# GLA chunk phase on the Vector engine: ordering of the intra-chunk score and chunk-state evacuations

A Trainium2 kernel in raw Bass, reviewed for correctness before it was run.

## The reference

~~~python
import jax
import jax.numpy as jnp
from jax import lax
import numpy as np
D_MODEL = 1024
BATCH = 1
SEQ = 1024
DEPTH = 2
CTX_LEN = 256
GRID_W = 64
NA_HEADS = 4
NA_HEAD_DIM = 64
NA_WIN_R = 8
NA_WIN_C = 16
WA_HEADS = 4
WA_KV_HEADS = 2
WA_HEAD_DIM = 64
WA_WINDOW = 128
WA_BLOCK = 128
GLA_HEADS = 4
GLA_DK = 64
GLA_DV = 128
GLA_GATE_RANK = 16
GLA_GATE_TAU = 16.0
GLA_CHUNK = 64
NA_WIDTH = NA_HEADS * NA_HEAD_DIM
WA_Q_WIDTH = WA_HEADS * WA_HEAD_DIM
WA_KV_WIDTH = WA_KV_HEADS * WA_HEAD_DIM
GLA_QK_WIDTH = GLA_HEADS * GLA_DK
GLA_V_WIDTH = GLA_HEADS * GLA_DV
MIX_WIDTH = NA_WIDTH + WA_Q_WIDTH + GLA_V_WIDTH
IN_WIDTH = 3 * NA_WIDTH + WA_Q_WIDTH + 2 * WA_KV_WIDTH + 2 * GLA_QK_WIDTH + 2 * GLA_V_WIDTH + 2 * GLA_GATE_RANK
FF_DIM = 2816
FF_CONV = 3
ROPE_THETA = 10000.0
EPS = 1e-6
kernel_name = 'hybrid_na_swa_gla_dit_trunk'
def rms_norm(x, g):
    xf = x.astype(jnp.float32)
    y = xf * lax.rsqrt(jnp.mean(xf * xf, axis=-1, keepdims=True) + EPS)
    return (y * g.astype(jnp.float32)).astype(x.dtype)
def modulate(x, g, shift, scale):
    return rms_norm(x, g) * (1 + scale) + shift
def split_heads(a, n_heads):
    return a.reshape(a.shape[0], a.shape[1], n_heads, a.shape[2] // n_heads)
def in_split_points():
    widths = (NA_WIDTH, NA_WIDTH, NA_WIDTH, WA_Q_WIDTH, WA_KV_WIDTH, WA_KV_WIDTH,
              GLA_QK_WIDTH, GLA_QK_WIDTH, GLA_V_WIDTH, GLA_V_WIDTH, GLA_GATE_RANK)
    points, acc = [], 0
    for w in widths:
        acc += w
        points.append(acc)
    return points
def mixer_inputs(h, w_in, gate_w, gate_b):
    (na_q, na_k, na_v, wa_q, wa_k, wa_v, g_q, g_k, g_v, g_out, lr_f, lr_b) = jnp.split(
        h @ w_in, in_split_points(), axis=-1)
    def log_decay(lr, d):
        logit = (lr @ gate_w[d] + gate_b[d]).astype(jnp.float32)
        return split_heads(jax.nn.log_sigmoid(logit) / GLA_GATE_TAU, GLA_HEADS)
    return dict(
        na_q=split_heads(na_q, NA_HEADS), na_k=split_heads(na_k, NA_HEADS), na_v=split_heads(na_v, NA_HEADS),
        wa_q=split_heads(wa_q, WA_HEADS), wa_k=split_heads(wa_k, WA_KV_HEADS), wa_v=split_heads(wa_v, WA_KV_HEADS),
        g_q=split_heads(g_q, GLA_HEADS) * GLA_DK ** -0.5, g_k=split_heads(g_k, GLA_HEADS),
        g_v=split_heads(g_v, GLA_HEADS), g_out=g_out,
        la_f=log_decay(lr_f, 0), la_b=log_decay(lr_b, 1))
def axial_rope(n_tokens, head_dim):
    t = jnp.arange(n_tokens)
    row = (t // GRID_W).astype(jnp.float32)
    col = (t % GRID_W).astype(jnp.float32)
    n_freq = head_dim // 4
    inv = ROPE_THETA ** (-jnp.arange(n_freq, dtype=jnp.float32) / n_freq)
    ang = jnp.concatenate([row[:, None] * inv, col[:, None] * inv], axis=-1)
    return jnp.cos(ang), jnp.sin(ang)
def apply_rope(x, cos, sin):
    x1, x2 = jnp.split(x.astype(jnp.float32), 2, axis=-1)
    c, s = cos[:, None, :], sin[:, None, :]
    return jnp.concatenate([x1 * c - x2 * s, x1 * s + x2 * c], axis=-1).astype(x.dtype)
def context_attention(q, k, v, sink=None):
    B, L, H, Dh = q.shape
    Lk, Hkv = k.shape[1], k.shape[2]
    G = H // Hkv
    qg = q.reshape(B, L, Hkv, G, Dh)
    s = jnp.einsum('bqkgd,blkd->bkgql', qg, k).astype(jnp.float32) * Dh ** -0.5
    if sink is not None:
        s_sink = jnp.broadcast_to(sink.astype(jnp.float32).reshape(1, Hkv, G, 1, 1), s.shape[:-1] + (1,))
        s = jnp.concatenate([s, s_sink], axis=-1)
    p = jax.nn.softmax(s, axis=-1)[..., :Lk].astype(v.dtype)
    return jnp.einsum('bkgql,blkd->bqkgd', p, v).reshape(B, L, H, Dh)
def neighbourhood_attention(q, k, v, k_ctx, v_ctx, rpb):
    B, S, H, Dh = q.shape
    rows = S // GRID_W
    win_r = min(NA_WIN_R, rows)
    scale = Dh ** -0.5
    qg = q.reshape(B, rows, GRID_W, H, Dh)
    kg = k.reshape(B, rows, GRID_W, H, Dh)
    vg = v.reshape(B, rows, GRID_W, H, Dh)
    col = jnp.arange(GRID_W)
    col_start = jnp.clip(col - NA_WIN_C // 2, 0, GRID_W - NA_WIN_C)
    col_idx = col_start[:, None] + jnp.arange(NA_WIN_C)[None, :]
    col_off = col_idx - col[:, None] + (NA_WIN_C - 1)
    n_nb = win_r * NA_WIN_C
    def one_row(r):
        rs = jnp.clip(r - win_r // 2, 0, rows - win_r)
        kn = lax.dynamic_slice_in_dim(kg, rs, win_r, axis=1)[:, :, col_idx]
        vn = lax.dynamic_slice_in_dim(vg, rs, win_r, axis=1)[:, :, col_idx]
        qr = lax.dynamic_index_in_dim(qg, r, axis=1, keepdims=False)
        row_off = rs + jnp.arange(win_r) - r + (NA_WIN_R - 1)
        bias = rpb[:, row_off][:, :, col_off].transpose(0, 2, 1, 3).astype(jnp.float32)
        s_nb = jnp.einsum('bqhd,brqjhd->bhqrj', qr, kn).astype(jnp.float32) * scale + bias[None]
        s_ctx = jnp.einsum('bqhd,blhd->bhql', qr, k_ctx).astype(jnp.float32) * scale
        s = jnp.concatenate([s_nb.reshape(B, H, GRID_W, n_nb), s_ctx], axis=-1)
        p = jax.nn.softmax(s, axis=-1).astype(v.dtype)
        p_nb = p[..., :n_nb].reshape(B, H, GRID_W, win_r, NA_WIN_C)
        return (jnp.einsum('bhqrj,brqjhd->bqhd', p_nb, vn)
                + jnp.einsum('bhql,blhd->bqhd', p[..., n_nb:], v_ctx))
    out = lax.map(one_row, jnp.arange(rows))
    return out.transpose(1, 0, 2, 3, 4).reshape(B, S, H, Dh)
def window_attention(q, k, v, k_ctx, v_ctx, sink):
    B, S, H, Dh = q.shape
    Hkv = k.shape[2]
    G = H // Hkv
    nb = S // WA_BLOCK
    n_loc = 3 * WA_BLOCK
    L = k_ctx.shape[1]
    scale = Dh ** -0.5
    def band(a):
        ap = jnp.pad(a, ((0, 0), (WA_BLOCK, WA_BLOCK), (0, 0), (0, 0))).reshape(B, nb + 2, WA_BLOCK, Hkv, Dh)
        return jnp.concatenate([ap[:, :-2], ap[:, 1:-1], ap[:, 2:]], axis=2)
    kb, vb = band(k), band(v)
    qb = q.reshape(B, nb, WA_BLOCK, Hkv, G, Dh)
    s_loc = jnp.einsum('bnqkgd,bnskd->bnkgqs', qb, kb).astype(jnp.float32) * scale
    q_pos = jnp.arange(nb)[:, None] * WA_BLOCK + jnp.arange(WA_BLOCK)[None, :]
    k_pos = jnp.arange(nb)[:, None] * WA_BLOCK - WA_BLOCK + jnp.arange(n_loc)[None, :]
    valid = ((jnp.abs(q_pos[:, :, None] - k_pos[:, None, :]) <= WA_WINDOW)
             & (k_pos[:, None, :] >= 0) & (k_pos[:, None, :] < S))
    s_loc = jnp.where(valid[None, :, None, None], s_loc, -jnp.inf)
    s_ctx = jnp.einsum('bnqkgd,blkd->bnkgql', qb, k_ctx).astype(jnp.float32) * scale
    s_sink = jnp.broadcast_to(sink.astype(jnp.float32).reshape(1, 1, Hkv, G, 1, 1), s_loc.shape[:-1] + (1,))
    p = jax.nn.softmax(jnp.concatenate([s_loc, s_ctx, s_sink], axis=-1), axis=-1).astype(v.dtype)
    o = (jnp.einsum('bnkgqs,bnskd->bnqkgd', p[..., :n_loc], vb)
         + jnp.einsum('bnkgql,blkd->bnqkgd', p[..., n_loc:n_loc + L], v_ctx))
    return o.reshape(B, S, H, Dh)
def gla_chunk_scan(q, k, v, log_a, state0):
    B, T, H, Dk = q.shape
    Dv = v.shape[-1]
    n = T // GLA_CHUNK
    def to_chunks(a):
        return a.astype(jnp.float32).reshape(B, n, GLA_CHUNK, H, a.shape[-1]).transpose(1, 0, 3, 2, 4)
    lower_tri = jnp.tril(jnp.ones((GLA_CHUNK, GLA_CHUNK), dtype=bool))[:, :, None]
    def step(state, inp):
        qc, kc, vc, gc = inp
        b = jnp.cumsum(gc, axis=2)
        b_last = b[:, :, -1:, :]
        o_inter = jnp.einsum('bhck,bhkv->bhcv', qc * jnp.exp(b), state)
        rel = jnp.exp(jnp.where(lower_tri, b[:, :, :, None, :] - b[:, :, None, :, :], -jnp.inf))
        att = jnp.einsum('bhtk,bhsk,bhtsk->bhts', qc, kc, rel)
        o_intra = jnp.einsum('bhts,bhsv->bhtv', att, vc)
        new_state = (jnp.exp(b_last[:, :, 0, :])[..., None] * state
                     + jnp.einsum('bhsk,bhsv->bhkv', kc * jnp.exp(b_last - b), vc))
        return new_state, o_inter + o_intra
    state, o = lax.scan(step, state0, (to_chunks(q), to_chunks(k), to_chunks(v), to_chunks(log_a)))
    o = o.transpose(1, 0, 3, 2, 4).reshape(B, T, H, Dv)
    return o.astype(v.dtype), state
def gla_final_state(k, v, log_a):
    b = jnp.cumsum(log_a.astype(jnp.float32), axis=1)
    w = jnp.exp(b[:, -1:] - b)
    return jnp.einsum('bthk,bthv->bhkv', k.astype(jnp.float32) * w, v.astype(jnp.float32))
def bidirectional_gla(q, k, v, la_f, la_b, q_c, k_c, v_c, la_f_c, la_b_c, need_ctx_out):
    B = k_c.shape[0]
    zero = jnp.zeros((B, GLA_HEADS, GLA_DK, GLA_DV), jnp.float32)
    rev = lambda a: jnp.flip(a, axis=1)
    if need_ctx_out:
        oc_f, s_f = gla_chunk_scan(q_c, k_c, v_c, la_f_c, zero)
        oc_b, s_b = gla_chunk_scan(rev(q_c), rev(k_c), rev(v_c), rev(la_b_c), zero)
        o_ctx = oc_f + rev(oc_b)
    else:
        s_f = gla_final_state(k_c, v_c, la_f_c)
        s_b = gla_final_state(rev(k_c), rev(v_c), rev(la_b_c))
        o_ctx = None
    o_f, _ = gla_chunk_scan(q, k, v, la_f, s_f)
    o_b, _ = gla_chunk_scan(rev(q), rev(k), rev(v), rev(la_b), s_b)
    return o_f + rev(o_b), o_ctx
def merge_groups(o_na, o_wa, o_gla, g_out, gla_norm_g, w_out):
    B, T = o_na.shape[:2]
    o_gla = rms_norm(o_gla, gla_norm_g).reshape(B, T, GLA_V_WIDTH) * jax.nn.silu(g_out)
    y = jnp.concatenate([o_na.reshape(B, T, NA_WIDTH), o_wa.reshape(B, T, WA_Q_WIDTH), o_gla], axis=-1)
    return y @ w_out
def conv_ffn(h, w_up, conv_w, conv_b, w_down):
    value, gate = jnp.split(h @ w_up, 2, axis=-1)
    gate = lax.conv_general_dilated(
        gate, conv_w[:, None, :].astype(gate.dtype), window_strides=(1,),
        padding=((FF_CONV // 2, FF_CONV // 2),), dimension_numbers=('NWC', 'WIO', 'NWC'),
        feature_group_count=FF_DIM) + conv_b
    return (jax.nn.gelu(gate, approximate=False) * value) @ w_down
def setup_inputs(seed: int = 0) -> dict:
    key = jax.random.key(seed)
    ks = jax.random.split(key, 20)
    def nrm(k, shape, scale):
        return jax.random.normal(k, shape, jnp.float32) * scale
    return {
        'x': nrm(ks[0], (BATCH, SEQ, D_MODEL), 1.0),
        'c': nrm(ks[1], (BATCH, D_MODEL), 1.0),
        'ctx': nrm(ks[2], (BATCH, CTX_LEN, D_MODEL), 1.0),
        'c_ctx': nrm(ks[3], (D_MODEL,), 1.0),
        'w_mod': nrm(ks[4], (DEPTH, D_MODEL, 6 * D_MODEL), 0.5 * D_MODEL ** -0.5),
        'b_mod': nrm(ks[5], (DEPTH, 6 * D_MODEL), 0.02),
        'norm1_g': 1.0 + nrm(ks[6], (DEPTH, D_MODEL), 0.05),
        'norm2_g': 1.0 + nrm(ks[7], (DEPTH, D_MODEL), 0.05),
        'w_in': nrm(ks[8], (DEPTH, D_MODEL, IN_WIDTH), D_MODEL ** -0.5),
        'na_rpb': nrm(ks[9], (DEPTH, NA_HEADS, 2 * NA_WIN_R - 1, 2 * NA_WIN_C - 1), 0.1),
        'wa_sink': nrm(ks[10], (DEPTH, WA_HEADS), 0.5),
        'gla_gate_w': nrm(ks[11], (DEPTH, 2, GLA_GATE_RANK, GLA_QK_WIDTH), GLA_GATE_RANK ** -0.5),
        'gla_gate_b': nrm(ks[12], (DEPTH, 2, GLA_QK_WIDTH), 0.1),
        'gla_norm_g': 1.0 + nrm(ks[13], (DEPTH, GLA_DV), 0.05),
        'w_out': nrm(ks[14], (DEPTH, MIX_WIDTH, D_MODEL), MIX_WIDTH ** -0.5),
        'ffn_w_up': nrm(ks[15], (DEPTH, D_MODEL, 2 * FF_DIM), D_MODEL ** -0.5),
        'ffn_conv_w': nrm(ks[16], (DEPTH, FF_CONV, FF_DIM), FF_CONV ** -0.5),
        'ffn_conv_b': nrm(ks[17], (DEPTH, FF_DIM), 0.02),
        'ffn_w_down': nrm(ks[18], (DEPTH, FF_DIM, D_MODEL), FF_DIM ** -0.5),
        'final_norm_g': 1.0 + nrm(ks[19], (D_MODEL,), 0.05),
    }
def reference(x, c, ctx, c_ctx, w_mod, b_mod, norm1_g, norm2_g, w_in, na_rpb, wa_sink,
              gla_gate_w, gla_gate_b, gla_norm_g, w_out, ffn_w_up, ffn_conv_w, ffn_conv_b,
              ffn_w_down, final_norm_g):
    S = x.shape[1]
    cos, sin = axial_rope(S, WA_HEAD_DIM)
    xc = ctx
    silu_c = jax.nn.silu(c)
    silu_cc = jax.nn.silu(c_ctx)
    for i in range(DEPTH):
        last = i == DEPTH - 1
        sh1, sc1, gt1, sh2, sc2, gt2 = jnp.split((silu_c @ w_mod[i] + b_mod[i])[:, None, :], 6, axis=-1)
        csh1, csc1, cgt1, csh2, csc2, cgt2 = jnp.split(silu_cc @ w_mod[i] + b_mod[i], 6, axis=-1)
        lat = mixer_inputs(modulate(x, norm1_g[i], sh1, sc1), w_in[i], gla_gate_w[i], gla_gate_b[i])
        cx = mixer_inputs(modulate(xc, norm1_g[i], csh1, csc1), w_in[i], gla_gate_w[i], gla_gate_b[i])
        o_na = neighbourhood_attention(lat['na_q'], lat['na_k'], lat['na_v'], cx['na_k'], cx['na_v'], na_rpb[i])
        o_wa = window_attention(apply_rope(lat['wa_q'], cos, sin), apply_rope(lat['wa_k'], cos, sin),
                                lat['wa_v'], cx['wa_k'], cx['wa_v'], wa_sink[i])
        o_gla, oc_gla = bidirectional_gla(lat['g_q'], lat['g_k'], lat['g_v'], lat['la_f'], lat['la_b'],
                                          cx['g_q'], cx['g_k'], cx['g_v'], cx['la_f'], cx['la_b'],
                                          not last)
        x = x + gt1 * merge_groups(o_na, o_wa, o_gla, lat['g_out'], gla_norm_g[i], w_out[i])
        x = x + gt2 * conv_ffn(modulate(x, norm2_g[i], sh2, sc2), ffn_w_up[i], ffn_conv_w[i], ffn_conv_b[i], ffn_w_down[i])
        if not last:
            oc_na = context_attention(cx['na_q'], cx['na_k'], cx['na_v'])
            oc_wa = context_attention(cx['wa_q'], cx['wa_k'], cx['wa_v'], wa_sink[i])
            xc = xc + cgt1 * merge_groups(oc_na, oc_wa, oc_gla, cx['g_out'], gla_norm_g[i], w_out[i])
            xc = xc + cgt2 * conv_ffn(modulate(xc, norm2_g[i], csh2, csc2), ffn_w_up[i], ffn_conv_w[i],
                                      ffn_conv_b[i], ffn_w_down[i])
    return rms_norm(x, final_norm_g)
_drawn_inputs = setup_inputs
def setup_inputs(seed=0):
    import zlib
    import numpy as np
    out = dict(_drawn_inputs(seed))
    spreads = {}
    factors = {'norm1_g': 2.794,
     'na_rpb': 8.0,
     'wa_sink': 64.0,
     'gla_gate_b': 6.297,
     'gla_norm_g': 5.349,
     'ffn_conv_b': 8.0,
     'norm2_g': 4.789}
    for name, (base, spread) in spreads.items():
        noise = np.random.default_rng([zlib.crc32(name.encode()), seed]).standard_normal(out[name].shape)
        drawn = base * np.exp(spread * noise) if base else spread * noise
        out[name] = jnp.asarray(drawn.astype(out[name].dtype))
    for name, factor in factors.items():
        out[name] = (out[name] * factor).astype(out[name].dtype)
    return out
~~~

## The kernel before

This version deadlocked:

~~~text
DeadlockException: Deadlock detected!
simulate(): machine quiescent with 48 timeline(s) still parked — deadlock:
  core 0 I-12146: parked on SemWait { wait: SyncWait { sync_type: semaphore, id: 158, ant_name: Some("bank1_20"), wait_mode: sem_ge_reg, wait_value: None, wait_reg: Some("DVE_tmp_12143") }, receive_overhead_ns: 7 }
  core 0 I-12147: parked on DeviceAcquire { device: Engine { engine: DVE, component: WAIT_STAGE }, role: OTHER, parts: DeviceParts { mask: 65535, mode: 0 } }
  core 0 I-12148: parked on DeviceAcquire { device: Engine { engine: DVE, component: WAIT_STAGE }, role: OTHER, parts: DeviceParts { mask: 65535, mode: 0 } }
  core 0 I-12149: parked on DeviceAcquire { device: Engine { engine: DVE, component: WAIT_STAGE }, role: OTHER, parts: DeviceParts { mask: 65535, mode: 0 } }
  core 0 I-12151: parked on DeviceAcquire { device: Engine { engine: DVE, component: WAIT_STAGE }, role: OTHER, parts: DeviceParts { mask: 65535, mode: 0 } }
  core 0 I-12152: parked on DeviceAcquire { device: Engine { engine: DVE, component: WAIT_STAGE }, role: OTHER, parts: DeviceParts { mask: 65535, mode: 0 } }
  core 0 I-12153: parked on DeviceAcquire { device: Engine { engine: DVE, component: WAIT_STAGE }, role: OTHER, parts: DeviceParts { mask: 65535, mode: 0 } }
  core 0 I-12154: parked on DeviceAcquire { device: Engine { engine: DVE, component: WAIT_STAGE }, role: OTHER, parts: DeviceParts { mask: 65535, mode: 0 } }
[cut]
~~~

Parts that the change does not touch are left out, as marked.

~~~python
from contextlib import ExitStack
import concourse.bass as bass
from concourse import mybir
F32 = mybir.dt.float32
F32R = mybir.dt.float32r
ALU = mybir.AluOpType
ACT = mybir.ActivationFunctionType
AX = mybir.AxisListType.X
P = 128
D = 1024
KT = D // P
DEPTH = 2
SEQ = 1024
CTX = 256
T = SEQ + CTX
NTOK = T // P
FF = 2816
NFF = FF // P
EPS = 1e-6
TAU = 16.0
HEADS = 4
CHUNK = 64
NCH = T // CHUNK
NCH_LAT = SEQ // CHUNK
NA_K, WA_K, G_K, LR, NA_Q, WA_Q, G_Q, G_OUT, NFM = 0, 2, 3, 5, 6, 8, 10, 12, 16
NA_V, WA_V, G_V, NTM = 0, 256, 384, 896
HALF = NTM // 2
MASKED = -1e30
CLAMP = 80.0 * TAU
DBG = False
# ... lines 31 to 34 left out
def build(nc, io, out):
    ctx = ExitStack()
    with ctx:
        def sb(name, shape, dt=F32):
            return ctx.enter_context(nc.sbuf_tensor(name, shape, dt))
        def shared(*specs):
            with ExitStack() as s:
                return [s.enter_context(nc.sbuf_tensor(n, shp, dt)) for n, shp, dt in specs]
        RUNS = [r for l in range(DEPTH)
# ... lines 44 to 46 left out
        def sem(name):
            if name not in sems:
                run = name.split("_")[0]
                if run in RUNS:
                    bank = banks[RUNS.index(run) % 2]
                    used = sum(1 for k in sems if k.split("_")[0] == run)
                    if used == len(bank):
                        bank.append(ctx.enter_context(nc.semaphore(f"bank{RUNS.index(run) % 2}_{used}")))
                    sems[name] = bank[used]
                else:
                    sems[name] = ctx.enter_context(nc.semaphore(name))
            return sems[name]
        proj_fm = nc.dram_tensor("proj_fm", (NFM * P, T), F32, kind="Internal").ap()
        proj_tm = nc.dram_tensor("proj_tm", (NTOK, P, NTM), F32, kind="Internal").ap()
        mix_fm = nc.dram_tensor("mix_fm", (KT, P, T), F32, kind=("ExternalOutput" if DBG else "Internal")).ap()
# ... lines 62 to 75 left out
        h_hi = dense.enter_context(nc.sbuf_tensor("h_hi", [P, KT, T], F32R))
        h_lo = dense.enter_context(nc.sbuf_tensor("h_lo", [P, KT, T], F32R))
# ... lines 78 to 99 left out
        (qd, kd, v_g, gw, gb, lr, t1, t2, b, xr, eq, ek, qp, kp, qpp, kT, att_f, att_b, U, S, oT, mask_f,
         mask_b, smask, c_ref, b_last, dif, d_last, d_ref, d_lr) = shared(
            ("qd", [P, 2, T], F32), ("kd", [P, 2, T], F32), ("v_g", [P, 2, NTOK, P], F32),
            ("gw", [32, 2, P], F32), ("gb", [P, 2, 1], F32), ("lr", [32, T], F32),
# ... lines 104 to 108 left out
            ("smask", [P, T], F32), ("c_ref", [P, NCH], F32), ("b_last", [P, NCH], F32),
            ("dif", [P, NCH], F32), ("d_last", [P, NCH], F32), ("d_ref", [P, NCH], F32), ("d_lr", [P, NCH], F32))
        (oT2, gsq, gvar, g_gate, gy) = shared(
            ("oT2_pad", [P, 1], F32), ("gsq", [P, 2, T], F32), ("gvar", [P, HEADS, T], F32),
            ("g_gate", [P, HEADS, T], F32), ("gy", [P, 2, T], F32)) if False else (None,) * 5
        ps = ctx.enter_context(nc.psum_tensor("ps", [P, 8, 512], F32))
# ... lines 115 to 125 left out
        NU = DEPTH * 12
# ... lines 127 to 345 left out
        KW = (5, 3)
        PIECES = ([(512, 256, 384), (0, 0, 256)], [(512, 0, 384)])
# ... lines 348 to 558 left out
                    if nl:
                        pieces += [(col, w0 * P + off, cnt) for col, off, cnt in PIECES[kind]]
                    for col, k0, cnt in pieces:
                        o = flat[:, 1024 * p + col:1024 * p + col + cnt]
                        pe.matmul(o, lhs, k_hi[:, kh, bass.ds(k0, cnt)], start=True, stop=False)
                        mm = pe.matmul(o, lhs, k_lo[:, kh, bass.ds(k0, cnt)], start=False, stop=True)
                    mm.then_inc(sem(s + "s_done"), 1)
                def turn_and_sum(h):
                    p = h % 2
                    unit = n * HEADS + h
                    ntile = nl // P + 2
                    pe.wait_ge(sem(s + "p_ready"), unit + 1)
                    for t in range(ntile):
                        mm = pe.transpose(ps[:, 4 + t // 4, (t % 4) * P:(t % 4 + 1) * P], Pm[:, p, t * P:(t + 1) * P], ident[:])
                    mm.then_inc(sem(s + "turned"), 1)
                    pe.wait_ge(sem(s + "turned"), unit + 1)
                    pe.sem_inc(sem(s + "p_free"), 1)
                    pe.sem_inc(sem(s + "s_free"), 1)
                    pe.wait_ge(sem(s + "pt_a"), unit + 1)
                    if ntile > 4:
                        pe.wait_ge(sem(s + "pt_b"), unit + 1)
                    if h == 0:
                        pe.wait_ge(sem(s + "o_norm"), n) if not isinstance(n, int) or n > 0 else None
                    vc = (h if kind == 0 else h // 2) * 64
                    for t in range(ntile):
                        kt = (w0 + t) if t < nl // P else SEQ // P + t - nl // P
                        mm = pe.matmul(ps[:, 6, h * 64:(h + 1) * 64], PT[:, p, t * P:(t + 1) * P],
                                       v_att[:, bass.ds(kt, 1), vc:vc + 64].rearrange("p o d -> p (o d)"),
                                       start=(t == 0), stop=(t == ntile - 1))
                    if h == HEADS - 1:
                        mm.then_inc(sem(s + "o_done"), 1)
                scores(0)
                scores(1)
                for h in range(HEADS):
                    turn_and_sum(h)
                    if h + 2 < HEADS:
                        scores(h + 2)
                pe.sem_inc(sem(s + "qb_free"), 1)
                pe.wait_ge(sem(s + "o_norm"), n + 1)
                if not isinstance(n, int) or n > 0:
                    pe.wait_ge(sem(s + "o_staged"), n)
                for g in range(2):
                    mm = pe.transpose(ps[:, 7, g * P:(g + 1) * P], o_att[:, u, g * P:(g + 1) * P], ident[:])
                mm.then_inc(sem(s + "o_turned"), 1)
            att_each(pe, l, kind, body)
        def gla_sp(sp, l):
            s = f"g{l}_"
            sp.dma_start(lr[:], proj_fm[LR * P:LR * P + 32, :]).then_inc(sem(s + "lr_in"), 16)
            sp.dma_start(smask[:], io["smask"]).then_inc(sem(s + "lr_in"), 16)
            sp.dma_start(mask_f[:], io["tri"][0]).then_inc(sem(s + "lr_in"), 16)
            sp.dma_start(mask_b[:], io["tri"][1]).then_inc(sem(s + "lr_in"), 16)
            with sp.Fori(0, 2) as i:
                for u in range(2):
                    h = i * 2 + u
                    sp.wait_ge(sem(s + "in_free"), h + 1)
                    for dup in range(2):
                        half = slice(64 * dup, 64 * dup + 64)
                        for dst, base in ((qd, G_Q), (kd, G_K)):
                            sp.dma_start(dst[half, u, :], proj_fm[bass.ds(h * 64 + base * P, 64), :]).then_inc(sem(f"{s}in{u}"), 16)
                    sp.dma_start(v_g[:, u], proj_tm[:, :, bass.ds(h * P + G_V, P)].rearrange("j p c -> p j c")).then_inc(sem(f"{s}in{u}"), 16)
                    sp.dma_start(gw[:, u:u + 1, :], io["gate_w"][l, bass.ts(h, 1)].rearrange("o r c -> r o c")).then_inc(sem(f"{s}in{u}"), 16)
                    sp.dma_start(gb[:, u:u + 1, :], io["gate_b"][l, bass.ts(h, 1)].rearrange("o p c -> p o c")).then_inc(sem(f"{s}in{u}"), 16)
        GIN = 16 * 7
        def gla_act(act, l):
            s = f"g{l}_"
            to = T if l == 0 else SEQ
            act.wait_ge(sem(s + "lr_in"), 64)
            with act.Fori(0, 2) as i:
                for u in range(2):
                    h = i * 2 + u
                    act.wait_ge(sem(s + "logit"), h + 1)
                    act.activation(t1[:], flat[:, 0:T], ACT.Abs, bias=gb[:, u, :]).then_inc(sem(s + "act_a"), 1)
                    act.wait_ge(sem(s + "act_a"), h * 3 + 1)
                    act.activation(t1[:], t1[:], ACT.Exp, scale=-1.0).then_inc(sem(s + "act_a"), 1)
                    act.wait_ge(sem(s + "act_a"), h * 3 + 2)
                    act.activation(t1[:], t1[:], ACT.Ln, bias=1.0).then_inc(sem(s + "act_a"), 1)
                    act.wait_ge(sem(s + "x"), h + 1)
                    act.activation(eq[:], xr[:], ACT.Exp, scale=1.0 / TAU).then_inc(sem(s + "eq"), 1)
                    act.activation(ek[:], xr[:], ACT.Exp, scale=-1.0 / TAU).then_inc(sem(s + "ek"), 1)
                    act.activation(d_last[:], b_last[:], ACT.Exp, scale=1.0 / TAU)
                    act.activation(d_ref[:], c_ref[:], ACT.Exp, scale=1.0 / TAU)
                    act.activation(d_lr[:], dif[:], ACT.Exp, scale=1.0 / TAU).then_inc(sem(s + "decay"), 1)
                    for r, n in enumerate((4, 4, 2)):
                        act.wait_ge(sem(s + "kt"), h * 3 + r + 1)
                        act.copy(kT[:, 4 * r:4 * r + n, :], ps[:, 5, 0:n * P].rearrange("p (j c) -> p j c", c=P))\
                           .then_inc(sem(s + "kt_out"), 1)
                    act.wait_ge(sem(s + "o"), h + 1)
                    act.copy(oT[:, bass.ts(h, 1), 0:to], flat[:, 0:to].unsqueeze(1)).then_inc(sem(s + "o_out"), 1)
        def gla_pe(pe, l):
            s = f"g{l}_"
            no = (T if l == 0 else SEQ) // P
            pe.sem_inc(sem(s + "in_free"), 2)
            pe.wait_ge(sem(s + "lr_in"), 64)
            pe.wait_ge(sem(s + "zeroed"), 2)
            with pe.Fori(0, 2) as i:
                for u in range(2):
                    h = i * 2 + u
                    pe.wait_ge(sem(f"{s}in{u}"), i * GIN + GIN)
                    pe.wait_ge(sem(s + "o_out"), h + 1)
                    for c, n in chunks(T):
                        mm = pe.matmul(flat[:, c:c + n], gw[:, u, :], lr[:, c:c + n], start=True, stop=True)
                    mm.then_inc(sem(s + "logit"), 1)
                    pe.wait_ge(sem(s + "kp"), h + 1)
                    for r, n in enumerate((4, 4, 2)):
                        pe.wait_ge(sem(s + "kt_out"), h * 3 + r + 1)
                        for j in range(n):
                            t = 4 * r + j
                            mm = pe.transpose(ps[:, 5, j * P:(j + 1) * P], kp[:, t * P:(t + 1) * P], ident[:])
                        mm.then_inc(sem(s + "kt"), 1)
                    pe.wait_ge(sem(s + "qp"), h + 1)
                    for r, n in enumerate((4, 4, 2)):
                        pe.wait_ge(sem(s + "att_out"), h * 3 + r + 1)
                        pe.wait_ge(sem(s + "kt_out"), h * 3 + r + 2)
                        pe.wait_ge(sem(s + "u_out"), h * 3 + r + 1)
                        for j in range(n):
                            t = 4 * r + j
                            pe.matmul(ps[:, 3, j * P:(j + 1) * P], kT[0:64, t, :], v_g[0:64, u, t, :], start=True, stop=True)
                            mm = pe.matmul(ps[:, 4, j * P:(j + 1) * P], kT[64:P, t, :], v_g[64:P, u, t, :], start=True, stop=True)
                        mm.then_inc(sem(s + "u"), 1)
                        for j in range(2 * n):
                            ch = 8 * r + j
                            cols = slice(ch * CHUNK, (ch + 1) * CHUNK)
                            pe.matmul(ps[0:CHUNK, 6, j * CHUNK:(j + 1) * CHUNK], kp[0:64, cols], qp[0:64, cols], start=True, stop=True)
                            mm = pe.matmul(ps[0:CHUNK, 7, j * CHUNK:(j + 1) * CHUNK], kp[64:P, cols], qp[64:P, cols], start=True, stop=True)
                        mm.then_inc(sem(s + "att"), 1)
                    pe.wait_ge(sem(s + "att_out"), h * 3 + 4)
                    pe.wait_ge(sem(s + "state"), h + 1)
                    pe.wait_ge(sem(s + "qpp"), h + 1)
                    for t in range(no):
                        o = flat[:, t * P:(t + 1) * P]
                        pe.matmul(o, v_g[:, u, t, :], att_f[:, t, :], start=True, stop=False)
                        pe.matmul(o, v_g[:, u, t, :], att_b[:, t, :], start=False, stop=False)
                        for e in range(2):
                            ch = 2 * t + e
                            mm = pe.matmul(flat[:, ch * CHUNK:(ch + 1) * CHUNK], S[:, ch, :],
                                           qpp[:, ch * CHUNK:(ch + 1) * CHUNK], start=False, stop=(e == 1))
                    mm.then_inc(sem(s + "o"), 1)
                    pe.wait_ge(sem(s + "o"), h + 1)
                    pe.sem_inc(sem(s + "in_free"), 1)
        def gla_pool(pool, l):
            s = f"g{l}_"
            pool.memset(att_f[:], 0.0).then_inc(sem(s + "zeroed"), 1)
            pool.memset(att_b[:], 0.0).then_inc(sem(s + "zeroed"), 1)
            pool.sem_inc(sem(s + "o_out"), 1)
            pool.sem_inc(sem(s + "kt_out"), 1)
            pool.sem_inc(sem(s + "att_out"), 1)
            pool.sem_inc(sem(s + "u_out"), 1)
            with pool.Fori(0, 2) as i:
                for u in range(2):
                    h = i * 2 + u
                    pool.wait_ge(sem(f"{s}in{u}"), i * GIN + GIN)
                    pool.wait_ge(sem(s + "o_out"), h + 1)
                    pool.wait_ge(sem(s + "ek"), h + 1)
                    pool.tensor_tensor(kp[:], kd[:, u, :], ek[:], ALU.mult).then_inc(sem(s + "kp"), 1)
                    pool.wait_ge(sem(s + "qp"), h + 1)
                    pool.wait_ge(sem(s + "decay"), h + 1)
                    pool.tensor_tensor(qpp[:].rearrange("p (n c) -> p n c", c=CHUNK), qp[:].rearrange("p (n c) -> p n c", c=CHUNK),
                                       d_ref[:].unsqueeze(2).broadcast_to([P, NCH, CHUNK]), ALU.mult).then_inc(sem(s + "qpp"), 1)
        def gla_dve(dve, l):
            s = f"g{l}_"
            no = (T if l == 0 else SEQ) // P
            dve.wait_ge(sem(s + "lr_in"), 64)
            dve.wait_ge(sem(s + "zeroed"), 2)
            order_f = list(range(NCH_LAT, NCH)) + list(range(NCH_LAT))
            order_b = list(range(NCH - 1, NCH_LAT - 1, -1)) + list(range(NCH_LAT - 1, -1, -1))
            dve.memset(S[0:64, order_f[0], :], 0.0).then_inc(sem(s + "s0"), 1)
            dve.memset(S[64:P, order_b[0], :], 0.0).then_inc(sem(s + "s0"), 1)
            dve.wait_ge(sem(s + "s0"), 2)
            bc = b[:].rearrange("p (n c) -> p n c", c=CHUNK)
            mid = CHUNK // 2
            per_head = 4 + 4 + 3
            with dve.Fori(0, 2) as i:
                for u in range(2):
                    h = i * 2 + u
                    st = [0]
                    def chain(ins):
                        st[0] += 1
                        ins.then_inc(sem(s + "dve_step"), 1)
                        dve.wait_ge(sem(s + "dve_step"), h * per_head + st[0])
                    dve.wait_ge(sem(s + "logit"), h + 1)
                    dve.wait_ge(sem(s + "act_a"), h * 3 + 1)
                    chain(dve.tensor_scalar(t2[:], flat[:, 0:T], gb[:, u, :], 0.0, ALU.add, ALU.min))
                    dve.wait_ge(sem(s + "act_a"), h * 3 + 3)
                    chain(dve.tensor_tensor(t2[:], t2[:], t1[:], ALU.subtract))
                    chain(dve.tensor_tensor_scan(b[0:64, :], smask[0:64, :], t2[0:64, :], 0.0, ALU.mult, ALU.add))
                    chain(dve.tensor_tensor_scan(b[64:P, ::-1], smask[64:P, ::-1], t2[64:P, ::-1], 0.0, ALU.mult, ALU.add))
                    dve.wait_ge(sem(s + "decay"), h) if False else None
                    chain(dve.tensor_copy(c_ref[0:64, :], bc[0:64, :, mid - 1]))
                    chain(dve.tensor_copy(c_ref[64:P, :], bc[64:P, :, mid]))
                    chain(dve.tensor_copy(b_last[0:64, :], bc[0:64, :, CHUNK - 1]))
                    chain(dve.tensor_copy(b_last[64:P, :], bc[64:P, :, 0]))
                    chain(dve.tensor_tensor(dif[:], b_last[:], c_ref[:], ALU.subtract))
                    chain(dve.tensor_tensor(xr[:].rearrange("p (n c) -> p n c", c=CHUNK), bc,
                                            c_ref[:].unsqueeze(2).broadcast_to([P, NCH, CHUNK]), ALU.subtract))
                    chain(dve.tensor_scalar(xr[:], xr[:], -CLAMP, CLAMP, ALU.max, ALU.min))
                    assert st[0] == per_head
                    dve.sem_inc(sem(s + "x"), 1)
                    dve.wait_ge(sem(f"{s}in{u}"), i * GIN + GIN)
                    dve.wait_ge(sem(s + "eq"), h + 1)
                    dve.scalar_tensor_tensor(qp[:], qd[:, u, :], 0.125, eq[:], ALU.mult, ALU.mult).then_inc(sem(s + "qp"), 1)
                    for r, n in enumerate((4, 4, 2)):
                        dve.wait_ge(sem(s + "att"), h * 3 + r + 1)
                        for dst, bank, m in ((att_f, 6, mask_f), (att_b, 7, mask_b)):
                            src = ps[0:CHUNK, bank, 0:2 * n * CHUNK].rearrange("p (j e c) -> p j e c", e=2, c=CHUNK)
                            for e in range(2):
                                ins = dve.tensor_tensor(dst[64 * e:64 * e + 64, 4 * r:4 * r + n, 64 * e:64 * e + 64],
                                                        src[:, :, e, :], m[:].unsqueeze(1).broadcast_to([CHUNK, n, CHUNK]), ALU.mult)
                        ins.then_inc(sem(s + "att_out"), 1)
                    dve.wait_ge(sem(s + "decay"), h + 1)
                    U2 = U[:].rearrange("p (j e) c -> p j e c", e=2)
                    d2 = d_lr[:].rearrange("p (j e) -> p j e", e=2)
                    for r, n in enumerate((4, 4, 2)):
                        dve.wait_ge(sem(s + "u"), h * 3 + r + 1)
                        for e in range(2):
                            ins = dve.tensor_tensor(U2[:, 4 * r:4 * r + n, e, :],
                                                    ps[:, 3 + e, 0:n * P].rearrange("p (j c) -> p j c", c=P),
                                                    d2[:, 4 * r:4 * r + n, e].unsqueeze(2).broadcast_to([P, n, P]), ALU.mult)
                        ins.then_inc(sem(s + "u_out"), 1)
                    dve.wait_ge(sem(s + "u_out"), h * 3 + 4)
                    for m in range(NCH - 1):
                        if m:
                            dve.wait_ge(sem(s + "s_step"), (h * (NCH - 1) + m) * 2 - 1)
                        dve.scalar_tensor_tensor(S[0:64, order_f[m + 1], :], S[0:64, order_f[m], :], d_last[0:64, order_f[m]:order_f[m] + 1],
                                                 U[0:64, order_f[m], :], ALU.mult, ALU.add).then_inc(sem(s + "s_step"), 1)
                        if m:
                            dve.wait_ge(sem(s + "s_step"), (h * (NCH - 1) + m) * 2)
                        dve.scalar_tensor_tensor(S[64:P, order_b[m + 1], :], S[64:P, order_b[m], :], d_last[64:P, order_b[m]:order_b[m] + 1],
                                                 U[64:P, order_b[m], :], ALU.mult, ALU.add).then_inc(sem(s + "s_step"), 1)
                    dve.wait_ge(sem(s + "s_step"), (h + 1) * (NCH - 1) * 2)
                    dve.sem_inc(sem(s + "state"), 1)
                    dve.wait_ge(sem(s + "o_out"), h + 2)
        gate_t = [U[:].rearrange("p n c -> p (n c)")[:, 0:T], U[:].rearrange("p n c -> p (n c)")[:, T:2 * T],
                  S[:].rearrange("p n c -> p (n c)")[:, 0:T], S[:].rearrange("p n c -> p (n c)")[:, T:2 * T]]
        var_t = [eq[:], ek[:], qp[:], kp[:]]
        def fin_sp(sp, l):
            s = f"f{l}_"
            to = T if l == 0 else SEQ
            for h in range(HEADS):
                sp.dma_start(gate_t[h][:, 0:to], proj_fm[(G_OUT + h) * P:(G_OUT + h + 1) * P, 0:to]).then_inc(sem(s + "gate_in"), 16)
            for h in range(HEADS):
                sp.wait_ge(sem(s + "y"), h + 1)
                sp.dma_start(mix_fm[4 + h, :, 0:to], oT[:, h, 0:to]).then_inc(sem(s + "y_out"), 16)
            sp.wait_ge(sem(s + "y_out"), 16 * HEADS)
        def fin_act(act, l):
            s = f"f{l}_"
            to = T if l == 0 else SEQ
            for h in range(HEADS):
                if h >= 2:
                    act.wait_ge(sem(s + "ssq"), h - 1)
                act.activation(qd[:, h % 2, 0:to], oT[:, h, 0:to], ACT.Square).then_inc(sem(s + "sq"), 1)
            for h in range(HEADS):
                act.wait_ge(sem(s + "var"), h + 1)
                act.activation(var_t[h][:, 0:to], var_t[h][:, 0:to], ACT.Sqrt).then_inc(sem(s + "std"), 1)
            act.wait_ge(sem(s + "gate_in"), 16 * HEADS)
            for h in range(HEADS):
                act.activation(gate_t[h][:, 0:to], gate_t[h][:, 0:to], ACT.Silu).then_inc(sem(s + "gate"), 1)
        def fin_pe(pe, l):
            s = f"f{l}_"
            to = T if l == 0 else SEQ
            for h in range(HEADS):
                pe.wait_ge(sem(s + "sq"), h + 1)
                if h >= 2:
                    pe.wait_ge(sem(s + "var"), h - 1)
                for c, n in chunks(to):
                    at = 1536 * (h % 2) + c
                    mm = pe.matmul(flat[:, at:at + n], ones[:], qd[:, h % 2, c:c + n], start=True, stop=True)
                mm.then_inc(sem(s + "ssq"), 1)
        def fin_dve(dve, l):
            s = f"f{l}_"
            to = T if l == 0 else SEQ
            for h in range(HEADS):
                dve.wait_ge(sem(s + "ssq"), h + 1)
                at = 1536 * (h % 2)
                dve.tensor_scalar(var_t[h][:, 0:to], flat[:, at:at + to], 1.0 / P, EPS, ALU.mult, ALU.add).then_inc(sem(s + "var"), 1)
            for h in range(HEADS):
                dve.wait_ge(sem(s + "std"), h + 1)
                dve.reciprocal(var_t[h][:, 0:to], var_t[h][:, 0:to]).then_inc(sem(s + "fd"), 1)
                dve.wait_ge(sem(s + "fd"), 2 * h + 1)
                dve.tensor_tensor(oT[:, h, 0:to], oT[:, h, 0:to], var_t[h][:, 0:to], ALU.mult).then_inc(sem(s + "fd"), 1)
                dve.wait_ge(sem(s + "fd"), 2 * h + 2)
                dve.wait_ge(sem(s + "gate"), h + 1)
                dve.scalar_tensor_tensor(oT[:, h, 0:to], oT[:, h, 0:to], gla_gain[:, l:l + 1], gate_t[h][:, 0:to],
                                         ALU.mult, ALU.mult).then_inc(sem(s + "y"), 1)
        def wo_tn(l):
            return T if l == 0 else SEQ
        def wo_sp(sp, l):
            s = f"o{l}_"
            tn = wo_tn(l)
            tile_load(sp, s, 0, 0, io["w_out"][l], None)
            tile_load(sp, s, 1, 1, io["w_out"][l], None)
            for k in range(KT):
                if k >= 2:
                    sp.wait_ge(sem(s + "y_lo"), k - 1)
                sp.dma_start(stage[:, k % 2, 0:tn], mix_fm[k, :, 0:tn]).then_inc(sem(f"{s}y_in{k % 2}"), 16)
            with sp.Fori(0, 3) as i:
                for u in range(2):
                    tile_load(sp, s, i * 2 + u + 2, u, io["w_out"][l], i * 2 + u + 1)
        def wo_act(act, l):
            s = f"o{l}_"
            tn = wo_tn(l)
            for t in range(2):
                tile_split_act(act, s, t, t)
            for k in range(KT):
                act.wait_ge(sem(f"{s}y_in{k % 2}"), 16 * (k // 2 + 1))
                act.copy(h_hi[:, k, 0:tn], stage[:, k % 2, 0:tn]).then_inc(sem(s + "y_hi"), 1)
            with act.Fori(1, 4) as i:
                for u in range(2):
                    tile_split_act(act, s, i * 2 + u, u)
        def wo_pool(pool, l):
            s = f"o{l}_"
            tn = wo_tn(l)
            for t in range(2):
                tile_split_pool(pool, s, t, t)
            with pool.Fori(1, 4) as i:
                for u in range(2):
                    tile_split_pool(pool, s, i * 2 + u, u)
        def wo_pe(pe, l):
            s = f"o{l}_"
            pe.sem_inc(sem(s + "w_free"), 2)
            pe.wait_ge(sem(s + "y_lo"), KT)
            with pe.Fori(0, 4) as i:
                for u in range(2):
                    tile_pe(pe, s, i * 2 + u, u, wo_tn(l))
        def wo_dve(dve, l):
            s = f"o{l}_"
            tn = wo_tn(l)
            dve.sem_inc(sem(s + "evac"), 2)
            for k in range(KT):
                dve.wait_ge(sem(s + "y_hi"), k + 1)
                dve.tensor_tensor(h_lo[:, k, 0:tn], stage[:, k % 2, 0:tn], h_hi[:, k, 0:tn], ALU.subtract)\
                   .then_inc(sem(s + "y_lo"), 1)
            with dve.Fori(0, 4) as i:
                for u in range(2):
                    t = i * 2 + u
                    dve.wait_ge(sem(s + "w_free"), t + 3)
                    for c, n, g in segments(tn):
                        xs = x[:, bass.ts(t, 1), c:c + n].rearrange("p o n -> p (o n)")
                        ins = dve.scalar_tensor_tensor(xs, flat[:, u * 1536 + c:u * 1536 + c + n],
                                                       mod[:, bass.ds(t + l * 48 + 2 * KT, 1), g:g + 1].rearrange("p o n -> p (o n)"),
                                                       xs, ALU.mult, ALU.add)
                    ins.then_inc(sem(s + "evac"), 1)
        GATE, VALUE, DOWN = 0, 1, 2
        def ffn_downs(tn):
            return [(m, c, n) for c, n in chunks(tn) for m in range(KT)]
        def ffn_sp(sp, l):
            s = f"u{l}_"
            with sp.Fori(0, NFF) as i:
                for kind in range(3):
                    src = io["w_up"][l] if kind < 2 else io["w_down"][l]
                    at = i * 2 + kind if kind < 2 else i
                    sp.wait_ge(sem(f"{s}raw_free{kind}"), i + 1)
                    sp.dma_start(fw_raw[:, kind:kind + 1, :], src[bass.ts(at, 1)].rearrange("o p n -> p o n"))\
                      .then_inc(sem(f"{s}w_in{kind}"), 16)
        def ffn_loop(eng, tile):
            tile(0, 0, False, False)
            with eng.Fori(0, NFF // 2 - 1) as i:
                tile(i * 2 + 1, 1, True, False)
                tile(i * 2 + 2, 0, True, False)
            tile(NFF - 1, 1, True, True)
        def ffn_act(act, l):
            s = f"u{l}_"
            tn = wo_tn(l)
            def split(i, kind, slot):
                act.wait_ge(sem(f"{s}w_in{kind}"), i * 16 + 16)
                act.wait_ge(sem(f"{s}w_free{kind}"), i + 1)
                act.copy(fw_hi[:, slot, :], fw_raw[:, kind, :]).then_inc(sem(f"{s}w_hi{kind}"), 1)
            def tile(i, u, down, last):
                split(i, VALUE, 1)
                split(i, DOWN, 2 + u)
                for j, (c, n) in enumerate(chunks(tn)):
                    act.wait_ge(sem(f"{s}gate{j}"), i + 1)
                    act.wait_ge(sem(s + "conv_free"), i + 1) if j == 0 else None
                    at = c + 1 if c < SEQ else c + 3
                    act.copy(G[:, at:at + n], ps[:, j, 0:n]).then_inc(sem(s + "g_out"), 1)
                if not last:
                    split(i + 1, GATE, 0)
                act.wait_ge(sem(s + "conv"), i + 1)
                act.activation(cv[:, 1:tn + 3 if tn > SEQ else tn + 1], cv[:, 1:tn + 3 if tn > SEQ else tn + 1], ACT.Gelu,
                               bias=conv_b[:, l, bass.ds(i, 1)]).then_inc(sem(s + "gelu"), 1)
                for j, (c, n) in enumerate(chunks(tn)):
                    act.wait_ge(sem(f"{s}hid{j}"), i + 1)
                    act.wait_ge(sem(s + "hid_free"), i + 1) if j == 0 else None
                    at = c + 1 if c < SEQ else c + 3
                    act.copy(hid_hi[:, u, c:c + n], cv[:, at:at + n]).then_inc(sem(f"{s}hid_hi{j}"), 1)
            act.wait_ge(sem(s + "pads"), 1)
            split(0, GATE, 0)
            ffn_loop(act, tile)
        def ffn_pool(pool, l):
            s = f"u{l}_"
            tn = wo_tn(l)
            pool.memset(G[:], 0.0).then_inc(sem(s + "pads"), 1)
            pool.sem_inc(sem(s + "conv_free"), 1)
            for kind in range(3):
                pool.sem_inc(sem(f"{s}raw_free{kind}"), 1)
            def split(i, kind, slot):
                pool.wait_ge(sem(f"{s}w_hi{kind}"), i + 1)
                pool.tensor_tensor(fw_lo[:, slot, :], fw_raw[:, kind, :], fw_hi[:, slot, :], ALU.subtract)\
                    .then_inc(sem(f"{s}w_lo{kind}"), 1)
                pool.wait_ge(sem(f"{s}w_lo{kind}"), i + 1)
                pool.sem_inc(sem(f"{s}raw_free{kind}"), 1)
            def tile(i, u, down, last):
                split(i, VALUE, 1)
                split(i, DOWN, 2 + u)
                if not last:
                    split(i + 1, GATE, 0)
                for j, (c, n) in enumerate(chunks(tn)):
                    at = c + 1 if c < SEQ else c + 3
                    pool.wait_ge(sem(f"{s}hid_hi{j}"), i + 1)
                    pool.tensor_tensor(hid_lo[:, u, c:c + n], cv[:, at:at + n], hid_hi[:, u, c:c + n], ALU.subtract)\
                        .then_inc(sem(f"{s}hid_lo{j}"), 1)
                pool.wait_ge(sem(f"{s}hid_lo{len(chunks(tn)) - 1}"), i + 1)
                pool.sem_inc(sem(s + "conv_free"), 1)
            split(0, GATE, 0)
            ffn_loop(pool, tile)
        def ffn_pe(pe, l):
# ... lines 974 to 998 left out
            def tile(i, u, with_down, last):
                d = 0
                for kind in (GATE, VALUE):
                    pe.wait_ge(sem(f"{s}w_lo{kind}"), i + 1)
                    wh = fw_hi[:, kind, :].rearrange("p (k m) -> p k m", m=P)
                    wl = fw_lo[:, kind, :].rearrange("p (k m) -> p k m", m=P)
                    for j, (c, n) in enumerate(cs):
                        if kind == GATE:
                            if not isinstance(i, int) or i > 0:
# ... lines 1008 to 1025 left out
        def ffn_dve(dve, l):
# ... lines 1027 to 1040 left out
            def tile(i, u, with_down, last):
# ... lines 1042 to 1061 left out
                some(1)
                for j, (c, n) in enumerate(cs):
                    at = c + 1 if c < SEQ else c + 3
                    dve.wait_ge(sem(f"{s}value{j}"), i + 1)
# ... lines 1066 to 1205 left out
def lay_out(inp):
# ... lines 1207 to 1209 left out
    L = DEPTH
# ... lines 1211 to 1271 left out
    io["rope"] = c(np.stack([np.tile(cos, (4, 1)), np.tile(np.concatenate([-sin, sin]), (2, 1))]))
# ... lines 1273 to 1279 left out
def program(arrays):
    import concourse.bacc as bacc
    nc = bacc.Bacc("TRN2", target_bir_lowering=False, num_devices=1)
    io = {k: nc.dram_tensor(f"in_{k}", v.shape, F32, kind="ExternalInput").ap() for k, v in arrays.items()}
    out = nc.dram_tensor("out_0", (KT, P, SEQ), F32, kind="ExternalOutput").ap()
# ... lines 1285 to 1294 left out
~~~

## The change

The gated-linear-attention phase works per head in three rounds of token tiles. For each round TensorE produces the chunk outer products in PSUM banks 3 and 4 and the intra-chunk scores in banks 6 and 7. The change makes VectorE drain both products of a round in the same trip, masked scores into `att_f`/`att_b` and decayed outer products into `U`, so that it consumes rounds in the order in which TensorE makes them. The wait for the decay factors moves ahead of the loop, because the first round now needs `d_lr`.

~~~diff
--- before.py
+++ after.py
@@ -755,20 +755,19 @@
                     dve.sem_inc(sem(s + "x"), 1)
                     dve.wait_ge(sem(f"{s}in{u}"), i * GIN + GIN)
                     dve.wait_ge(sem(s + "eq"), h + 1)
                     dve.scalar_tensor_tensor(qp[:], qd[:, u, :], 0.125, eq[:], ALU.mult, ALU.mult).then_inc(sem(s + "qp"), 1)
+                    dve.wait_ge(sem(s + "decay"), h + 1)
+                    U2 = U[:].rearrange("p (j e) c -> p j e c", e=2)
+                    d2 = d_lr[:].rearrange("p (j e) -> p j e", e=2)
                     for r, n in enumerate((4, 4, 2)):
                         dve.wait_ge(sem(s + "att"), h * 3 + r + 1)
                         for dst, bank, m in ((att_f, 6, mask_f), (att_b, 7, mask_b)):
                             src = ps[0:CHUNK, bank, 0:2 * n * CHUNK].rearrange("p (j e c) -> p j e c", e=2, c=CHUNK)
                             for e in range(2):
                                 ins = dve.tensor_tensor(dst[64 * e:64 * e + 64, 4 * r:4 * r + n, 64 * e:64 * e + 64],
                                                         src[:, :, e, :], m[:].unsqueeze(1).broadcast_to([CHUNK, n, CHUNK]), ALU.mult)
                         ins.then_inc(sem(s + "att_out"), 1)
-                    dve.wait_ge(sem(s + "decay"), h + 1)
-                    U2 = U[:].rearrange("p (j e) c -> p j e c", e=2)
-                    d2 = d_lr[:].rearrange("p (j e) -> p j e", e=2)
-                    for r, n in enumerate((4, 4, 2)):
                         dve.wait_ge(sem(s + "u"), h * 3 + r + 1)
                         for e in range(2):
                             ins = dve.tensor_tensor(U2[:, 4 * r:4 * r + n, e, :],
                                                     ps[:, 3 + e, 0:n * P].rearrange("p (j c) -> p j c", c=P),
~~~

## The check

The check is the build for the chip, then a run in the instruction-level simulator with its race detector on. The run must end, and the outputs must be finite and agree with the reference within bounds. The ways it can end:

A. it passes
B. a data race: two accesses to the same memory (SBUF, PSUM or DRAM) that nothing orders, a PSUM bank conflict among them
C. a semaphore race: a wait that different increments can meet, or an increment or clear that is not ordered with a wait and can change what the wait sees
D. deadlock or hang: instructions wait on each other for ever, whether the build finds the cycle, the simulator stops, or the run times out
E. NaN or inf turns up in an output or on the way
F. wrong values: finite, but they differ from the reference by more than the check allows
G. a read of memory that was never written or still holds another tile's data, or an access out of bounds
H. the build refuses the kernel: no space, an operand or instruction that the hardware rules do not allow, or a check of the builder such as low-precision accumulation
I. the chip stops the program with an error

## The review, before the run

**Deadlock, the main risk.** In round r TensorE waits `att_out >= 3h+r+1`, `kt_out >= 3h+r+2` and `u_out >= 3h+r+1`. Pool seeds each of these with 1.

In the old order VectorE wanted `att` for all three rounds before its first `u_out`. At h=0, r=1 TensorE needs `u_out >= 2` while VectorE waits `att >= 2`, which is a cycle. Numbering the semaphores by first use in SP, ACT, PE order puts `att` at index 20. That fits the reported park on `bank1_20`.

In the new order VectorE takes att r, raises `att_out` to 3h+r+2, takes u r, and raises `u_out` to 3h+r+2. Those are exactly the values that TensorE's round r+1 needs. TensorE posts `u` before `att`, so VectorE's `u` wait is already met.

**Moved wait.** `decay` needs only `x` on ScalarE and comes before ScalarE's `kt` waits. VectorE posts `x` earlier, so the early wait closes no cycle. It also covers `d_last`, which ScalarE issues before `d_lr`.

**Other counts per head.**
- `dve_step`: 4+4+3 = 11 chained steps, as `per_head` states.
- `s_step`: 19×2 = 38. The forward wait `(19h+m)*2-1` names forward step m-1, and the backward wait names backward step m-1.
- `in{u}`: 4+1+1+1 = 7 DMAs, equal to `GIN`. `in_free` starts at 2 and gains 1 per head after `o`.
- `o_out`: seed 1 plus one per head. VectorE leaves a head at h+2.
- The Pool seeds cannot be confused with later increments. Each later increment depends on a TensorE wait that the seed satisfied.

**PSUM.**
- Banks 0–2 hold logits, then o. `o_out` guards the rewrite, and `act_a` keeps ScalarE's and VectorE's logit reads apart.
- Bank 5 is guarded by `kt`/`kt_out`.
- Banks 3/4 and 6/7 are rewritten only after both VectorE drains of the previous round. ScalarE touches only bank 5 then.
- In the o stage `start=True` clears bits over the bank (the Trainium skill, "PSUM — Partial Sum Buffer"). Groups run one at a time over 128 columns, so earlier finished tiles keep their data and both 64-column state products accumulate on set bits. Safe.

**SBUF reuse.**
- `U` is read by the state chain after `u_out >= 3h+4`. The next head overwrites it after `s_step` and `o_out`.
- `S` for the next head is written after `o_out >= h+2`, so TensorE has finished reading it.
- `att_f`/`att_b` are read after `att_out >= 3h+4`. Off-diagonal blocks come from Pool's memset, ordered by `zeroed`.
- `kp`, `qp`, `qpp`, `kT`, `d_ref`: every rewrite follows the previous head's `o` through `o_out` or `x`.
- VectorE read-after-write pairs carry semaphore waits, and the new order adds no such pair.

**Coverage and shapes.** 4+4+2 tiles give 20 chunks, so all of `U`, `kT` and the diagonal blocks are written. `S` takes one zeroed start per direction plus 19 steps. `d2[:, 4r:4r+n, e]` and bank `3+e` both mean chunk 2t+e.

**Numerics.** `qp` carries exp(b−c_ref) and `kp` its inverse; `U*d_lr` gives exp(b_last−b). The chunk orders run context first in both directions, as the reference does. Decay is roughly 0.1 per step at these input scales, so unmasked products stay far from overflow and the mask never meets an inf.

**After this phase.** `fin_*` counts close: `fd` is 2 per head, and `ssq`/`var` guard the two slots. It reuses `U`, `S`, `eq`, `ek`, `qp` and `kp`, which is safe only if a phase boundary separates it from the scan. That boundary lies in lines not shown.

**Least trust.** The old run stopped at the second round of the first head, so the state chain, o stage, `fin`, `wo`, FFN and layer 1 were not reached in it. FFN is only partly visible, though its visible ACT/Pool/SP order shows no cycle. The reset of the alternating semaphore banks is also unseen.

Chances: A 0.72, B 0.06, C 0.03, D 0.06, E 0.02, F 0.07, G 0.02, H 0.01, I 0.01.

Forecast: A

## The result

The version passed the check.

## Why

**The failed version decides most of this.** It differs from the passing one only in the order of VectorE's two drains and the place of the `decay` wait.

In TensorE's code, the three waits of round r stand after round r-1's `att` increment and before round r's matmuls. In the earlier VectorE code, every `u_out` increment stood in a second loop, after all three `att` waits.

Take the first head, round 1. VectorE waits for `att >= 2`, which TensorE posts only at the end of round 1. TensorE's round 1 waits for `u_out >= 2`, and only Pool's seed of 1 has arrived. The next increment lies behind VectorE's `att` waits. That is a closed cycle.

The printed report shows VectorE parked on `bank1_20`. If semaphores are first named in SP, ACT, PE order, index 20 of this run is `att`. The order of those calls is in lines left out.

**Rounds in the new order.** One trip waits `dve.wait_ge(sem(s + "att"), h * 3 + r + 1)`, raises `att_out`, waits for `u`, and raises `u_out`. With the seeds, both reach 3h+r+2 after round r, which is what round r+1 on TensorE asks for. TensorE posts `u` before `att`, so the `u` wait is already met. A small slip would bring the hang back: with `dve.wait_ge(sem(s + "u_out"), h * 3 + 4)` inside the loop, round 0 would wait for 3h+4 when only 3h+2 can exist (not run).

**The moved `decay` wait.** ScalarE posts `decay` after `x`, and before its own waits on `kt`. VectorE posts `x` and `qp` above the new wait, so nothing that ScalarE, Pool or TensorE needs to get there is held back. The wait directly orders the write of `d_lr` before the first `U` write. Left below the loop, it would leave only an indirect path through ScalarE's program order, `kt_out` and TensorE's `att` and `u` (not run).

**PSUM banks 3, 4, 6 and 7.** TensorE rewrites them only after both counts rise, and each increment sits on the last drain of its group on the same engine. Dropping the `u_out` wait on TensorE would also have removed the cycle. In the earlier order it would then have let TensorE overwrite banks 3 and 4 before VectorE had read the earlier rounds' products (not run).

**`U` and the state chain.** The chain starts after `u_out >= 3h+4`, which is the seed plus three per head through head h. The next head writes `U` only after `s_step` reaches 38(h+1) and `o_out` reaches h+2.

**Numbers.** Both products of a round are unchanged. The rounds still cover ten token tiles, which are twenty chunks, and the check found the outputs within bounds.

**Not settled.** The cut report does not show the other engines' waits. The pass does not test each ordering claim alone, and the phase boundary and bank resets are in lines left out.

## On a chip

The Trainium skill, "ScalarE: Activation LUTs", describes `Exp` as a piecewise cubic with errors measured up to 165 ULP, and this phase builds its decays from `Exp` and `Ln`. Whether the check's bounds leave room for that is not shown. The repaired cycle was one of semaphore counts in program order, so by the code its absence does not depend on timing.

## The review in hindsight

The forecast was right, and one step decided it: the review set VectorE's posted values beside TensorE's wait values and found "Those are exactly the values that TensorE's round r+1 needs." It also reconstructed the old cycle from the seed of 1, and asked whether the moved `decay` wait could close a new one, which was the only other ordering that the change touched.

Two supports were weaker than they read. The match of `att` to `bank1_20` assumes SP, ACT, PE naming order. The review names that order without saying that the lines that fix it are left out. "Decay is roughly 0.1 per step at these input scales" is given without the working behind it. Neither carries the verdict. Most of the remaining doubt was rightly placed on phases the earlier run had not reached.

## What to carry to other kernels

When a producer makes two products per round and waits for both to be drained before the next round, the consumer must drain both within the round. Draining all rounds of one product first deadlocks at round 1 when the buffers hold a single round. For such a change, write the seed, the posted value and the awaited value for two successive rounds on both engines. Then check that no wait moved earlier depends, directly or through other engines, on something its own engine posts only after that wait.
